# A change to a kernel

A Trainium2 kernel in Tile. Each change is traced through the code before it is run; then its result is given, and at the end why.

## The inputs

From the reference program:

~~~python
D_MODEL = 1024
BATCH = 1
SEQ = 512
DEPTH = 2
N_EVEN = (DEPTH + 1) // 2
N_ODD = DEPTH // 2
POOL_WINDOWS = (2, 4, 8, 16)
N_POOL_GROUPS = len(POOL_WINDOWS)
POOL_DIM = D_MODEL // 2
POOL_GROUP = POOL_DIM // N_POOL_GROUPS
HEAD_DIM = 64
N_HEADS = (D_MODEL // 2) // HEAD_DIM
N_KV_HEADS = 2
GQ = N_HEADS // N_KV_HEADS
Q_DIM = N_HEADS * HEAD_DIM
KV_DIM = N_KV_HEADS * HEAD_DIM
WINDOW = 128
BLOCK = 128
ROPE_THETA = 10000.0
MIX_IN_DIM = POOL_DIM + Q_DIM + 2 * KV_DIM
MIX_OUT_DIM = POOL_DIM + Q_DIM
MAX_POS_OFFSET = 1024
SSM_EXPAND = 2
SSM_D_INNER = SSM_EXPAND * D_MODEL
SSM_HEAD_DIM = 64
SSM_HEADS = SSM_D_INNER // SSM_HEAD_DIM
SSM_GROUPS = 8
SSM_STATE = 128
SSM_CONV = 4
SSM_CHUNK = 128
SSM_CONV_DIM = SSM_D_INNER + 2 * SSM_GROUPS * SSM_STATE
SSM_IN_DIM = SSM_D_INNER + SSM_CONV_DIM + SSM_HEADS
D_FF = 2816
FFN_CONV = 3
NORM_EPS = 1e-6
SSM_NORM_EPS = 1e-5
kernel_name = "hybrid_pool_swa_ssd_convffn"
~~~

The reference program's inputs, by name, type and shape:

~~~text
x: float32 [1, 512, 1024]
positions: int32 [1, 512]
norm_mix: float32 [2, 1024]
norm_ffn: float32 [2, 1024]
norm_final: float32 [1024]
mix_w_in: float32 [1, 1024, 1280]
pool_w: float32 [1, 4, 128, 128]
pool_scale: float32 [1, 512]
attn_sinks: float32 [1, 8]
mix_w_out: float32 [1, 1024, 1024]
ssm_w_in: float32 [1, 1024, 6176]
ssm_conv_w: float32 [1, 4, 4096]
ssm_conv_b: float32 [1, 4096]
ssm_dt_bias: float32 [1, 32]
ssm_A_log: float32 [1, 32]
ssm_D: float32 [1, 32]
ssm_norm: float32 [1, 2048]
ssm_w_out: float32 [1, 2048, 1024]
ffn_w_up: float32 [2, 1024, 5632]
ffn_conv_w: float32 [2, 3, 5632]
ffn_conv_b: float32 [2, 5632]
ffn_w_down: float32 [2, 2816, 1024]
~~~

## The kernel

This version passes the check below. Parts that the changes do not touch are left out, as marked.

~~~python
import math
from contextlib import ExitStack
import numpy as np
import concourse.bacc as bacc
import concourse.bass as bass
import concourse.tile as tile
from concourse import mybir
from concourse._compat import with_exitstack
from concourse.bass_utils import run_bass_kernel_spmd
F32 = mybir.dt.float32
F32R = mybir.dt.float32r
I32 = mybir.dt.int32
# ... lines 13 to 17 left out
P = 128
T = 512
NB = T // P
D = 1024
KD = D // P
# ... lines 23 to 26 left out
GROUPS = 8
POOL_WINDOWS = (2, 4, 8, 16)
EPS = 1e-6
SSM_EPS = 1e-5
C_NMIX = 0
C_NFFN = 16
C_NFIN = 32
C_PSC = 40
C_FW = 44
C_FB = C_FW + 2 * 3 * 44
C_SW = C_FB + 2 * 44
C_SB = C_SW + 4 * 32
C_SNW = C_SB + 32
C_SD = C_SNW + 16
NPAR = C_SD + 16
K_ID = 0
K_TRI = 128
K_ONE = 256
K_MASK = 384
K_INVF = 640
K_CNT = 641
# ... lines 48 to 54 stand in the diff
PI_C2 = 0.0019350051879882812
PI_C3 = 3.0199159795074593e-07
PI_LIM = 3.1415925
@with_exitstack
def trunk_kernel(ctx: ExitStack, tc: tile.TileContext, io):
    nc = tc.nc
    V, A, G, PE = nc.vector, nc.scalar, nc.gpsimd, nc.tensor
    cp = ctx.enter_context(tc.tile_pool(name="cp", bufs=1))
    wp = ctx.enter_context(tc.tile_pool(name="wp", bufs=2))
    sp = ctx.enter_context(tc.tile_pool(name="sp", bufs=2))
    tp = ctx.enter_context(tc.tile_pool(name="tp", bufs=2))
    pp = ctx.enter_context(tc.tile_pool(name="pp", bufs=2, space=PSUM))
    dp = ctx.enter_context(tc.tile_pool(name="dp", bufs=1, space=DRAM))
    uid = [0]
    def nm(s):
        uid[0] += 1
        return f"{s}{uid[0]}"
    def at(tag="A", dt=F32R):
        return sp.tile([P, T], dt, tag="A", name=nm("a"), bufs=16)
    def ct(dt=F32):
        return sp.tile([P, T], dt, tag="C", name=nm("c"), bufs=16)
    def bt(dt=F32R):
        return sp.tile([P, 4, T], dt, tag="B", name=nm("b"), bufs=4)
    def t2(tag, bufs, dt=F32):
        return tp.tile([P, T], dt, tag=tag, name=nm(tag), bufs=bufs)
    def mm():
        return pp.tile([P, T], F32, tag="mm", name=nm("mm"), bufs=4)
    def aux():
        return pp.tile([P, T], F32, tag="aux", name=nm("ax"), bufs=2)
    def yps2():
        return pp.tile([P, 2, T], F32, tag="yp", name=nm("yp"), bufs=1)
    x = cp.tile([P, KD, T], F32, name="x")
    par = cp.tile([P, NPAR], F32, name="par")
    con = cp.tile([P, NCON], F32, name="con")
    row = cp.tile([P, 72], F32, name="row")
    nc.sync.dma_start(par[:, :C_NFFN], io["par"][:, :C_NFFN])
    nc.sync.dma_start(x[:, 0, :], io["xT"][:, 0, :])
    idle = t2("sq", 2)
    V.memset(idle[:], 1.0)
    first = tp.tile([P, 1], F32, tag="first", name="first", bufs=1)
    V.memset(first[:], 1.0)
    A.activation(first[:], first[:], AF.Copy)
    ips = aux()
    for _ in range(WARMUP):
        PE.matmul(ips[:], lhsT=idle[:, P : 2 * P], rhs=idle[:], start=True, stop=True)
    ident = con[:, K_ID : K_ID + P]
    tri = con[:, K_TRI : K_TRI + P]
    swap = con[:, K_ROT : K_ROT + P]
    ones = con[:, K_ONE : K_ONE + P]
    def pc(c):
        return par[:, c : c + 1]
    def load_split(src, kt=8, cols=P):
        w = wp.tile([P, 8, P], F32, tag="w", name=nm("w"), bufs=3)
        h = wp.tile([P, 8, P], F32R, tag="wh", name=nm("wh"), bufs=3)
        l = wp.tile([P, 8, P], F32R, tag="wl", name=nm("wl"), bufs=3)
        nc.sync.dma_start(w[:, :kt, :cols], src)
        A.activation(h[:, :kt, :cols], w[:, :kt, :cols], AF.Copy)
        V.tensor_tensor(out=l[:, :kt, :cols], in0=w[:, :kt, :cols],
                        in1=h[:, :kt, :cols].bitcast(F32), op=ALU.subtract)
        return h, l
    def gemm(ps, ws, kt, rh, rl, first=True, last=True, ts=slice(0, T)):
        h, l = ws
        for k in range(kt):
# ... lines 118 to 123 stand in the diff
                               op0=ALU.mult, op1=ALU.subtract)
    class Stat:
        def __init__(self, count, width=T, lanes=(G,), late=0):
            self.n, self.w, self.lanes, self.late = 0, width, lanes, count - late
            self.parts = []
        def add(self, src):
            w = self.w
            lane = self.n % len(self.lanes)
            self.n += 1
            if len(self.parts) <= lane or self.n > self.late:
                sq = t2("X" if self.n > self.late + 1 else "sacc", 2)
                A.activation(sq[:, :w], src, AF.Square)
                self.parts.append(sq)
            else:
# ... lines 138 to 145 stand in the diff
                    PE.matmul(ps[:, c : c + 1], lhsT=part[:, c * P : (c + 1) * P], rhs=ones[:, 0:1],
                              start=i == 0, stop=i == len(self.parts) - 1)
            sm = tp.tile([P, 4, NB], F32, tag="rt", name=nm("rt"), bufs=2)
            v, s, r, q = (sm[:, i, :nb] for i in range(4))
            V.tensor_scalar(v, ps[:, 0:nb], 1.0 / dim, eps, op0=ALU.mult, op1=ALU.add)
            A.activation(s, v, AF.Sqrt)
            V.reciprocal(r, s)
# ... lines 153 to 167 stand in the diff
        def split(self, k):
            h, l = at(), at()
            split_scaled(x[:, k, :], pc(self.wcol0 + k), h[:], l[:])
            self.hs.append(h[:])
            self.ls.append(l[:])
        def square(self, k):
            self.stat.add(x[:, k, :])
        def tile(self, k):
            self.split(k)
            self.square(k)
    def add_residual(n, ps, rb=None):
        if rb is not None:
            t = t2("p", 3)
            V.tensor_tensor(out=t[:], in0=ps[:], in1=rb[:], op=ALU.mult)
            V.tensor_tensor(out=x[:, n, :], in0=x[:, n, :], in1=t[:], op=ALU.add)
        else:
            V.tensor_tensor(out=x[:, n, :], in0=ps[:], in1=x[:, n, :], op=ALU.add)
    def scaled(ps, rb, out):
        V.tensor_tensor(out=out, in0=ps, in1=rb[:], op=ALU.mult)
    def conv(src, dst, taps, b):
        A.activation(dst, src, AF.Identity, scale=pc(taps[-1]), bias=pc(b))
        for s in range(1, len(taps)):
            V.scalar_tensor_tensor(out=dst[:, s:], in0=src[:, : T - s], scalar=pc(taps[-1 - s]),
                                   in1=dst[:, s:], op0=ALU.mult, op1=ALU.add)
    def finish_out(down, nj, kh, kl):
        H = T // 2
        warm = tp.tile([P, 1], F32, tag="warm", name="warm", bufs=1)
        A.activation(warm[:], ones[:, 0:1], AF.Sqrt)
        ws = []
        for n in range(KD):
            w = wp.tile([P, 8, P], F32, tag="w", name=nm("w"), bufs=3)
            nc.sync.dma_start(w[:, :nj, :], down[n])
            hl = []
            for q in range(2):
                h, l = ((ct(F32R) if n >= KD // 2 else at()).rearrange("p (k m) -> p k m", k=4) for _ in range(2))
                wq = w[:, 4 * q : 4 * q + 4, :]
                A.activation(h, wq, AF.Copy)
                V.tensor_tensor(out=l, in0=wq, in1=h.bitcast(F32), op=ALU.subtract)
                hl.append((h, l))
            ws.append(hl)
        def run(ts):
            w = ts.stop - ts.start
            stat = Stat(KD, w, late=1)
            for n in range(KD):
                ps = mm()
                for q in range(2):
                    gemm(ps[:, :w], ws[n][q], 4, kh[4 * q :], kl[4 * q :], first=q == 0, last=q == 1, ts=ts)
                V.tensor_tensor(out=x[:, n, ts], in0=ps[:, :w], in1=x[:, n, ts], op=ALU.add)
                stat.add(x[:, n, ts])
            return stat
        body, rest = slice(0, H), slice(H, T)
        rb, _ = run(body).finish(D, EPS)
        stat = run(rest)
        for k in range(KD):
            V.scalar_tensor_tensor(out=x[:, k, body], in0=x[:, k, body], scalar=pc(C_NFIN + k),
                                   in1=rb[:, :H], op0=ALU.mult, op1=ALU.mult)
            nc.sync.dma_start(io["out"][k * P : (k + 1) * P, body], x[:, k, body])
        os = [tp.tile([P, 4, H], F32, tag="X", name=nm("o"), bufs=2) for _ in range(2)]
        for k in range(KD):
            A.activation(os[k // 4][:, k % 4, :], x[:, k, rest], AF.Copy, scale=pc(C_NFIN + k))
        pb, _ = stat.finish(D, EPS, copy=False)
        out = io["out"].rearrange("(k p) t -> p k t", p=P)
        for k in range(0, KD, 2):
            o = os[k // 4][:, k % 4 : k % 4 + 2, :]
            V.tensor_tensor(out=o, in0=o, in1=pb[:, :H].unsqueeze(1).to_broadcast([P, 2, H]), op=ALU.mult)
            nc.sync.dma_start(out[:, k : k + 2, rest], o)
    def ffn(layer, cur, nxt):
        rb, _ = cur.stat.finish(D, EPS)
        up, down = io["wup"], io["wdn"]
        for part, (j0, nj) in enumerate(FF_PARTS):
            kh, kl = [], []
            if part % 2 == 0 and layer == 0 or part % 2 == 1 and layer == 1:
                for j in range(nj):
                    kh.append(ct(F32R)[:])
                    kl.append(ct(F32R)[:])
            else:
                for q in range((nj + 3) // 4):
                    h4, l4 = bt(), bt()
                    for i in range(min(4, nj - 4 * q)):
                        kh.append(h4[:, i, :])
                        kl.append(l4[:, i, :])
            for jj in range(nj):
                j = j0 + jj
                cc = []
                for half in range(2):
                    f = half * NF + j
                    ws = load_split(up[layer, f])
                    ps = mm()
                    gemm(ps[:], ws, KD, cur.hs, cur.ls)
                    p = t2("p", 3)
                    scaled(ps[:], rb, p[:])
                    c = t2("acc", 3)
                    w0 = C_FW + layer * 132 + f
                    conv(p[:], c[:], (w0, w0 + 44, w0 + 88), C_FB + layer * 44 + f)
                    cc.append(c)
                u, g = cc
                A.activation(g[:], g[:], AF.Silu)
                V.tensor_tensor(out=u[:], in0=u[:], in1=g[:], op=ALU.mult)
                A.activation(kh[jj], u[:], AF.Copy)
                V.tensor_tensor(out=kl[jj], in0=u[:], in1=kh[jj].bitcast(F32), op=ALU.subtract)
            if part == len(FF_PARTS) - 1 and nxt is None:
                finish_out(down[layer, :, :, j0 : j0 + nj, :], nj, kh, kl)
                return
            for n in range(KD):
                ws = load_split(down[layer, n, :, j0 : j0 + nj, :], nj)
                ps = mm()
                gemm(ps[:], ws, nj, kh, kl)
# ... lines 275 to 281 stand in the diff
        phase, shift, sign = (con[:, K_PH + i : K_PH + i + 1] for i in range(3))
        V.tensor_copy(ang[:], pos[:])
        V.tensor_scalar(ang[:], ang[:], con[:, K_INVF : K_INVF + 1], 0.0, op0=ALU.mult, op1=ALU.add)
        V.tensor_scalar(n[:], ang[:], INV2PI, phase, op0=ALU.mult, op1=ALU.add)
        V.tensor_scalar(n[:], n[:], MAGIC, MAGIC, op0=ALU.add, op1=ALU.subtract)
        V.scalar_tensor_tensor(out=r[:], in0=n[:], scalar=-PI_C1, in1=ang[:], op0=ALU.mult, op1=ALU.add)
        V.scalar_tensor_tensor(out=r[:], in0=n[:], scalar=-PI_C2, in1=r[:], op0=ALU.mult, op1=ALU.add)
        V.scalar_tensor_tensor(out=r[:], in0=n[:], scalar=-PI_C3, in1=r[:], op0=ALU.mult, op1=ALU.add)
# ... lines 290 to 295 stand in the diff
            t = t2("L", 3)
            for head in range(2):
                nc.sync.dma_start(t[64 * head : 64 * head + 64, :], r[64 * half : 64 * half + 64, :])
            res.append(t)
        return res
# ... lines 301 to 331 stand in the diff
                G.tensor_copy(dst[:, :sh], src[:, :sh])
                G.tensor_tensor(out=dst[:, sh:], in0=src[:, sh:], in1=src[:, : T - sh], op=ALU.add)
# ... lines 334 to 381 stand in the diff
            V.tensor_tensor(out=es, in0=row[:, 64:72], in1=m, op=ALU.subtract)
            A.activation(es, es, AF.Exp)
            for i in range(8):
                si = sms[i][:, k0:]
                A.activation(si, si, AF.Exp, bias=neg[:, i : i + 1], accum_out=l[:, i : i + 1])
            V.tensor_tensor(out=l, in0=l, in1=es, op=ALU.add)
            V.reciprocal(r, l)
# ... lines 389 to 435 stand in the diff
        nc.sync.dma_start(wd[:], io["wdt"])
        wn = par[:, C_NMIX + 8 : C_NMIX + 16].unsqueeze(2).to_broadcast([P, KD, NH])
        V.tensor_tensor(out=wd[:], in0=wd[:], in1=wn, op=ALU.mult)
        dfm = mm()
        for k in range(KD):
            q = slice(k % 4 * NH, k % 4 * NH + NH)
            PE.matmul(dfm[q, :], lhsT=wd[:, k, :], rhs=x[:, k, :], start=k < 4, stop=k >= 4)
        dfs = t2("p", 3)
        A.activation(dfs[:], dfm[:], AF.Copy)
        dps = aux()
        for c in range(NB):
            PE.transpose(dps[:, c * P : (c + 1) * P], dfs[:, c * P : (c + 1) * P], ident)
        sd = cp.tile([P, 7, P], F32, name="sd")
        dt, av, acs, dec, dbc, e1, e2 = (sd[:, i, :] for i in range(7))
        def v3(a):
            return a.rearrange("p (c h) -> p c h", h=NH)
        V.reduce_sum(v3(dt), dps.rearrange("p (c q h) -> p c h q", c=NB, q=4), axis=AX.X)
        V.tensor_tensor(out=v3(dt), in0=v3(dt), in1=rt.unsqueeze(2).to_broadcast([P, NB, NH]), op=ALU.mult)
        V.tensor_tensor(out=v3(dt), in0=v3(dt), in1=row[:, 0:NH].unsqueeze(1).to_broadcast([P, NB, NH]),
                        op=ALU.add)
        A.activation(e1, dt, AF.Abs)
        A.activation(e1, e1, AF.Exp, scale=-1.0)
        V.tensor_scalar(e2, e1, 2.0, 0.0, op0=ALU.add, op1=ALU.add)
        V.reciprocal(e2, e2)
        V.tensor_tensor(out=e1, in0=e1, in1=e2, op=ALU.mult)
        V.tensor_tensor(out=e2, in0=e1, in1=e1, op=ALU.mult)
        V.tensor_scalar(av, e2, 1.0 / 17.0, 0.0, op0=ALU.mult, op1=ALU.add)
        for d in (15.0, 13.0, 11.0, 9.0, 7.0, 5.0, 3.0):
            V.scalar_tensor_tensor(out=av, in0=av, scalar=1.0 / d, in1=e2, op0=ALU.add, op1=ALU.mult)
        V.scalar_tensor_tensor(out=av, in0=av, scalar=1.0, in1=e1, op0=ALU.add, op1=ALU.mult)
        V.tensor_scalar(e1, dt, 0.0, 0.0, op0=ALU.max, op1=ALU.add)
        V.scalar_tensor_tensor(out=dt, in0=av, scalar=2.0, in1=e1, op0=ALU.mult, op1=ALU.add)
        ea = tp.tile([P, NH], F32, tag="ea", name="ea", bufs=1)
        A.activation(ea[:], row[:, NH : 2 * NH], AF.Exp)
        V.scalar_tensor_tensor(out=v3(av), in0=v3(dt), scalar=-1.0,
                               in1=ea[:].unsqueeze(1).to_broadcast([P, NB, NH]), op0=ALU.mult, op1=ALU.mult)
        ps = aux()
        PE.matmul(ps[:, 0:P], lhsT=tri, rhs=av, start=True, stop=True)
        PE.matmul(ps[:, P : 2 * P], lhsT=ones, rhs=av, start=True, stop=True)
        PE.matmul(ps[:, 2 * P : 3 * P], lhsT=av, rhs=tri, start=True, stop=True)
        V.tensor_copy(acs, ps[:, 0:P])
        V.tensor_tensor(out=dec, in0=ps[:, P : 2 * P], in1=acs, op=ALU.subtract)
        A.activation(dec, dec, AF.Exp)
        A.activation(dbc, ps[:, P : 2 * P], AF.Exp)
# ... lines 480 to 482 left out
        stat = Stat(16)
        y4 = [bt(F32) for _ in range(4)]
        yv = [y4[i // 4][:, i % 4, :] for i in range(16)]
        def project(t):
            ws = load_split(io["wsi"][t])
            ps = mm()
            gemm(ps[:], ws, KD, cur.hs, cur.ls)
            return ps
        def project_conv(t, dst):
            ps = project(t)
            p = t2("p", 3)
            scaled(ps[:], rb, p[:])
            c = t - 16
            conv(p[:], dst, tuple(C_SW + 32 * i + c for i in range(4)), C_SB + c)
            A.activation(dst, dst, AF.Silu)
        for g in range(GROUPS):
            zs, xs = [], []
            for i in range(2):
                ps = project(2 * g + i)
                z = ct()
                scaled(ps[:], rb, z[:])
                A.activation(z[:], z[:], AF.Silu)
# ... lines 505 to 512 left out
            pb = aux()
# ... lines 514 to 517 left out
            X = tp.tile([P, NB, 4, 64], F32, tag="X", name=nm("X"), bufs=2)
            XD = tp.tile([P, 3, 4, 64], F32, tag="XD", name=nm("XD"), bufs=1)
            dt4, dec4 = (v3(a)[:, :, 4 * g : 4 * g + 4].unsqueeze(3) for a in (dt, dec))
            for t in range(2):
# ... lines 522 to 524 left out
                hs = slice(2 * t, 2 * t + 2)
                V.tensor_tensor(out=X[:, :, hs, :], in0=px.rearrange("p (c h d) -> p c h d", c=NB, h=2),
                                in1=dt4[:, :, hs, :].to_broadcast([P, NB, 2, 64]), op=ALU.mult)
            G.tensor_tensor(out=XD[:], in0=X[:, 0:3], in1=dec4[:, 0:3].to_broadcast([P, 3, 4, 64]),
                            op=ALU.mult)
            pcb = aux()
            for c in range(NB):
                cs = slice(c * P, (c + 1) * P)
                PE.matmul(pcb[:, cs], lhsT=Bt[:, cs], rhs=Ct[:, cs], start=True, stop=True)
            cb = ct()
            V.tensor_tensor(out=cb.rearrange("p (c l) -> p c l", c=NB),
                            in0=pcb.rearrange("p (c l) -> p c l", c=NB),
                            in1=tri.unsqueeze(1).to_broadcast([P, NB, P]), op=ALU.mult)
            Y2 = yps2()
            Y = [Y2[:, t, :] for t in range(2)]
            prev = None
            for c in range(NB):
                cs = slice(c * P, (c + 1) * P)
                h0 = c * NH + 4 * g
                R = tp.tile([P, 4, P], F32, tag="R", name=nm("R"), bufs=3)
                nc.sync.dma_start(R[:], scr[h0 : h0 + 4, :].partition_broadcast(P))
                L = tp.tile([P, 4, P], F32, tag="L", name=nm("L"), bufs=3)
                for r in range(4):
                    V.tensor_scalar(L[:, r, :], R[:, r, :], acs[:, h0 + r : h0 + r + 1], 0.0,
                                    op0=ALU.subtract, op1=ALU.min)
                A.activation(L[:], L[:], AF.Exp)
                V.tensor_tensor(out=L[:], in0=L[:], in1=cb[:, cs].unsqueeze(1).to_broadcast([P, 4, P]),
                                op=ALU.mult)
                if c:
                    A.activation(R[:], R[:], AF.Exp)
                    G.tensor_tensor(out=R[:], in0=R[:], in1=Ct[:, cs].unsqueeze(1).to_broadcast([P, 4, P]),
                                    op=ALU.mult)
                yr = [Y2[(r % 2) * 64 : (r % 2) * 64 + 64, r // 2, cs] for r in range(4)]
                for r in range(4):
                    PE.matmul(yr[r], lhsT=X[:, c, r, :], rhs=L[:, r, :], start=True, stop=c == 0)
                if c:
                    for r in range(4):
                        PE.matmul(yr[r], lhsT=prev[:, r, :], rhs=R[:, r, :], start=False, stop=True)
                if c < NB - 1:
                    pst = aux()[:, :256].rearrange("p (r d) -> p r d", r=4)
                    PE.matmul(pst, lhsT=Bk[:, cs], rhs=XD[:, c], start=True, stop=True)
                    new = tp.tile([P, 4, 64], F32, tag="S", name=nm("S"), bufs=3)
                    if c == 0:
                        V.tensor_copy(new[:], pst)
                    else:
                        for r in range(4):
                            V.scalar_tensor_tensor(out=new[:, r, :], in0=prev[:, r, :],
                                                   scalar=dbc[:, h0 + r : h0 + r + 1], in1=pst[:, r, :],
                                                   op0=ALU.mult, op1=ALU.add)
                    prev = new
            for t in range(2):
                f = 2 * g + t
                V.scalar_tensor_tensor(out=yv[f], in0=xs[t][:], scalar=pc(C_SD + f), in1=Y[t],
                                       op0=ALU.mult, op1=ALU.add)
                V.tensor_tensor(out=yv[f], in0=yv[f], in1=zs[t][:], op=ALU.mult)
                stat.add(yv[f])
        kh, kl = [], []
        for f in range(16):
            h, l = (at(), at()) if f < 8 else (ct(F32R), ct(F32R))
            split_scaled(yv[f], pc(C_SNW + f), h[:], l[:])
            kh.append(h[:])
            kl.append(l[:])
        rb2 = None
        for n in range(KD):
            ps = mm()
            for half in range(2):
                ws = load_split(io["wso"][n, :, 8 * half : 8 * half + 8, :])
                gemm(ps[:], ws, 8, kh[8 * half :], kl[8 * half :], first=half == 0, last=half == 1)
            if rb2 is None:
                rb2, _ = stat.finish(2 * D, SSM_EPS)
# ... lines 595 to 631 stand in the diff
def _constants():
    c = np.zeros((P, NCON), np.float32)
    i = np.arange(P)
    c[:, K_ID : K_ID + P] = np.eye(P)
    c[:, K_TRI : K_TRI + P] = i[:, None] <= i[None, :]
    c[:, K_ROT : K_ROT + P] = np.eye(P)[i ^ 32]
    c[:, K_PH] = np.where(i < 64, 0.25, 0.0)
    c[:, K_PH + 1] = np.where(i < 64, 0.5 * math.pi, 0.0)
    c[:, K_PH + 2] = np.where((i >= 64) & (i % 64 < 32), -1.0, 1.0)
    c[:, K_ONE : K_ONE + P] = 1.0
    rel = i[:, None] + P - np.arange(2 * P)[None, :]
    c[:, K_MASK : K_MASK + 256] = np.where((rel >= 0) & (rel < P), 0.0, -1e30)
    inv = (10000.0 ** (-np.arange(0, 64, 2) / 64.0)).astype(np.float32)
    c[:, K_INVF] = inv[i % 32]
    t = np.arange(16)
    for g, w in enumerate(POOL_WINDOWS):
        c[:, K_CNT + 16 * g : K_CNT + 16 * (g + 1)] = w / np.minimum(t + 1, w)
    return c
def _tiled(w):
    k, n = w.shape
    return np.ascontiguousarray(w.reshape(k // P, P, n // P, P).transpose(2, 1, 0, 3))
def _cols(v):
    return v.reshape(-1, P).T
def _layout(i):
    i = {k: np.asarray(v) for k, v in i.items()}
    a = {}
    a["xT"] = np.ascontiguousarray(i["x"][0].T.reshape(KD, P, T).transpose(1, 0, 2))
    a["pos"] = np.ascontiguousarray(i["positions"].reshape(1, T))
# ... lines 660 to 662 left out
    a["wmi"] = _tiled(i["mix_w_in"][0][:, cols])
    wmo = _tiled(i["mix_w_out"][0][np.concatenate([np.arange(512), 512 + qcols])])
    a["wmo"] = np.ascontiguousarray(wmo.reshape(4, 2, P, 2, 4, P).transpose(3, 0, 2, 1, 4, 5).reshape(2, 4, P, 8, P))
    a["poolw"] = np.ascontiguousarray(i["pool_w"][0].transpose(1, 0, 2))
    wsi = i["ssm_w_in"][0]
    a["wsi"] = _tiled(wsi[:, : 6144])
    a["wdt"] = np.ascontiguousarray(wsi[:, 6144:].reshape(KD, P, NH).transpose(1, 0, 2))
# ... lines 670 to 672 left out
    par = [_cols(i["norm_mix"]), _cols(i["norm_ffn"]), _cols(i["norm_final"]), _cols(i["pool_scale"]),
           _cols(i["ffn_conv_w"]), _cols(i["ffn_conv_b"]), _cols(i["ssm_conv_w"]), _cols(i["ssm_conv_b"]),
           _cols(i["ssm_norm"]), _cols(np.repeat(i["ssm_D"].reshape(-1), 64))]
    a["par"] = np.ascontiguousarray(np.concatenate(par, axis=1))
    a["row"] = np.concatenate([i["ssm_dt_bias"].reshape(-1), i["ssm_A_log"].reshape(-1),
                               i["attn_sinks"].reshape(-1)]).reshape(1, 72)
    a["con"] = _constants()
    return a
def kernel(**inputs):
    arrays = _layout(inputs)
    nc = bacc.Bacc("TRN2", target_bir_lowering=False, num_devices=1)
    io = {k: nc.dram_tensor(k, v.shape, mybir.dt.from_np(v.dtype), kind="ExternalInput").ap()
          for k, v in arrays.items()}
    io["out"] = nc.dram_tensor("out", (D, T), F32, kind="ExternalOutput").ap()
    with tile.TileContext(nc, schedule_with_timeline_sim=True) as tc:
        trunk_kernel(tc, io)
    r = run_bass_kernel_spmd(nc, [arrays], core_ids=[0])
    return np.ascontiguousarray(r.results[0]["out"].T)[None]
~~~

## The check

Each version is built for the chip and then run in the instruction-level simulator with its race detector on. The run must end, and the outputs must be finite and agree with the reference within bounds. A version can fail by a data race, a semaphore race, a deadlock, NaN or inf, wrong values, a read of memory that it has not written, or a refusal by the build. The simulator fills memory that was never written with NaN and refuses most reads of bytes that still belong to an earlier tile. Tile gives a tile its slot at its first write; tiles of one tag take their slots in the order in which the code first writes them, while other ready work may be reordered; a deadlock over slots is found when the kernel is built. The race detector takes semaphore waits and drains, with what follows from them, as order. Queue order serves between TensorE's matmuls and transposes, except in the row-tile case below; on another engine it does not order a compute instruction's write after an earlier compute instruction's read, whatever the distance. It also counts as data races, when nothing orders them, two engines on one PSUM bank and 32-partition quadrant, reads included; two matmuls from different row tiles of one tiling mode into one bank and quadrant; and two Pool instructions in which different Q7 cores both read or both write the same 16 partitions, the cores being counted from each operand's start partition. A wait on an engine's compute instruction covers its earlier compute instructions. Most reads of SBUF or PSUM bytes last written under another tensor's name are refused, padding included.

## Change 1, to the kernel above

~~~diff
--- before.py
+++ after.py
@@ -48,7 +48,12 @@
 K_PH = K_CNT + 64
 K_ROT = K_PH + 3
 NCON = K_ROT + P
+PE_ENGINE = mybir.EngineType.PE
 WARMUP = 3
+HURRY = 3000
+SCORES_AT = ((56, 62), (66, 70), (75, 79), (88, 92))
+ATTEND_AT = ((84,), (94, 97), (100, 103), (106, 109))
+POOL_AT = (89, 85, 81, 76)
 INV2PI = 1.0 / (2.0 * math.pi)
 MAGIC = 12582912.0
 PI_C1 = 6.28125
@@ -118,6 +123,39 @@
             PE.matmul(ps, lhsT=h[:, k, :], rhs=rh[k][:, ts], start=first and k == 0, stop=False)
             PE.matmul(ps, lhsT=h[:, k, :], rhs=rl[k][:, ts], start=False, stop=False)
             PE.matmul(ps, lhsT=l[:, k, :], rhs=rh[k][:, ts], start=False, stop=last and k == kt - 1)
+    class Line:
+        def __init__(self, start=0):
+            self.n, self.steps, self.sides = start, [], []
+        def product(self, ws, kt, hs, ls, done, part=lambda w: w):
+            got = {}
+            def step(k):
+                if k == 0:
+                    got["ps"], got["ws"] = mm(), [part(w) for w in ws()]
+                gemm(got["ps"][:], [w[:, k : k + 1, :] for w in got["ws"]], 1, hs[k:], ls[k:],
+                     first=k == 0, last=k == kt - 1)
+                if k == kt - 1:
+                    done(got["ps"])
+            self.steps += [(lambda k=k: step(k)) for k in range(kt)]
+        def at(self, pos, fn):
+            self.sides.append((pos, len(self.sides), fn))
+        def run(self):
+            todo = sorted(self.sides, key=lambda s: s[:2])
+            for i, step in enumerate(self.steps):
+                while todo and todo[0][0] <= self.n + i:
+                    todo.pop(0)[2]()
+                step()
+            for _, _, fn in todo:
+                fn()
+    def ahead(loads):
+        ready = []
+        def more():
+            if loads:
+                ready.append(loads.pop(0)())
+        more()
+        def take():
+            more()
+            return ready.pop(0)
+        return take
     def split_scaled(src, wcol, h, l):
         A.activation(h, src, AF.Copy, scale=wcol)
         V.scalar_tensor_tensor(out=l, in0=src, scalar=wcol, in1=h.bitcast(F32),
@@ -138,8 +176,8 @@
                 sq, acc = t2("sq", 2), self.parts[lane]
                 A.activation(sq[:, :w], src, AF.Square)
                 self.lanes[lane].tensor_tensor(out=acc[:, :w], in0=acc[:, :w], in1=sq[:, :w], op=ALU.add)
-        def finish(self, dim, eps, copy=True):
-            w, nb = self.w, self.w // P
+        def sums(self, dim, eps):
+            nb = self.w // P
             ps = aux()
             for c in range(nb):
                 for i, part in enumerate(self.parts):
@@ -153,15 +191,21 @@
             V.scalar_tensor_tensor(out=q, in0=r, scalar=-0.5, in1=r, op0=ALU.mult, op1=ALU.mult)
             V.tensor_tensor(out=q, in0=q, in1=v, op=ALU.mult)
             V.scalar_tensor_tensor(out=r, in0=q, scalar=1.5, in1=r, op0=ALU.add, op1=ALU.mult)
+            return r
+        def spread(self, r, copy=True):
+            w, nb = self.w, self.w // P
             pb = aux()
             for c in range(nb):
                 PE.matmul(pb[:, c * P : (c + 1) * P], lhsT=r[:, c : c + 1].to_broadcast([P, P]), rhs=ident,
                           start=True, stop=True)
             if not copy:
-                return pb, r
+                return pb
             rb = t2("rb", 1)
             A.activation(rb[:, :w], pb[:, :w], AF.Copy)
-            return rb, r
+            return rb
+        def finish(self, dim, eps, copy=True):
+            r = self.sums(dim, eps)
+            return self.spread(r, copy), r
     class Next:
         def __init__(self, wcol0, lanes=(G,)):
             self.wcol0, self.stat, self.hs, self.ls = wcol0, Stat(KD, lanes=lanes), [], []
@@ -275,7 +319,7 @@
                 add_residual(n, ps)
                 if part == len(FF_PARTS) - 1:
                     nxt.tile(n)
-    def rope_tables(rb):
+    def rope_angles():
         pos = t2("p", 3, I32)
         nc.sync.dma_start(pos[:], io["pos"].partition_broadcast(P))
         ang, n, r = t2("acc", 3), t2("p", 3), t2("L", 3)
@@ -290,6 +334,8 @@
         V.tensor_scalar(r[:], r[:], shift, PI_LIM, op0=ALU.add, op1=ALU.min)
         V.tensor_scalar(r[:], r[:], -PI_LIM, 0.0, op0=ALU.max, op1=ALU.add)
         A.activation(r[:], r[:], AF.Sin, scale=sign)
+        return r
+    def rope_tables(r, rb):
         V.tensor_tensor(out=r[:], in0=r[:], in1=rb[:], op=ALU.mult)
         res = []
         for half in range(2):
@@ -301,31 +347,51 @@
     def mixer(cur, nxt, first_ps):
         poolw = tp.tile([P, 4, P], F32, tag="R", name="poolw", bufs=3)
         nc.sync.dma_start(poolw[:], io["poolw"])
-        rb, rt = cur.stat.finish(D, EPS)
         hp, lp, ha, la = bt(), bt(), bt(), bt()
-        def project(t):
-            if t < len(first_ps):
-                return first_ps[t]
-            ps = mm()
-            gemm(ps[:], load_split(io["wmi"][t]), KD, cur.hs, cur.ls)
-            return ps
-        def unrotated(t):
-            ps = project(t)
+        line = Line(2 * KD)
+        take = ahead([lambda t=t: load_split(io["wmi"][t]) for t in (2, 3, 4, 5, 9, 8, 7, 6)]
+                     + [lambda h=h, n=n: load_split(io["wmo"][h, n]) for h in range(2) for n in range(4)])
+        scale, tables, ub, po = {}, [], {}, {}
+        def unrotated(ps):
             f, s = ct(), ct()
             A.activation(f[:], ps[:], AF.Copy)
             for b in range(4):
                 G.dma_start(s[32 * b : 32 * b + 32, :], f[32 * (b ^ 1) : 32 * (b ^ 1) + 32, :])
             return f, s
         def rotate(f, s):
+            cos, sin = tables
             G.tensor_tensor(out=f[:], in0=f[:], in1=cos[:], op=ALU.mult)
             V.tensor_tensor(out=s[:], in0=s[:], in1=sin[:], op=ALU.mult)
             V.tensor_tensor(out=f[:], in0=f[:], in1=s[:], op=ALU.add)
-            return f
-        def pool(g, w):
-            ps = project(6 + g)
-            ub = ct()
-            scaled(ps[:], rb, ub[:])
-            src = ub
+        raw = [unrotated(first_ps[0])]
+        vf = t2("p", 3)
+        vt = tp.tile([P, 3, 4, 64], F32, tag="XD", name="vt", bufs=1).rearrange("p a b c -> p (a b c)")
+        A.activation(vf[:], first_ps[1][:], AF.Copy)
+        angles = rope_angles()
+        def sums():
+            scale["rt"] = cur.stat.sums(D, EPS)
+        def spread():
+            scale["rb"] = cur.stat.spread(scale["rt"])
+            tables.extend(rope_tables(angles, scale["rb"]))
+            rotate(*raw[0])
+        def values():
+            pv = aux()
+            for c in range(NB):
+                PE.transpose(pv[:, c * P : (c + 1) * P], vf[:, c * P : (c + 1) * P], ident)
+            for c in range(NB):
+                A.activation(vt[:, c * P : (c + 1) * P], pv[:, c * P : (c + 1) * P], AF.Copy,
+                             scale=scale["rt"][:, c : c + 1])
+        def query(ps):
+            raw.append(unrotated(ps))
+            if tables:
+                rotate(*raw[-1])
+            else:
+                late.append(raw[-1])
+        late = []
+        def pooled(g, ps):
+            ub[g] = t2("R", 3) if g >= 2 else t2("L", 3) if g else ct()
+            scaled(ps[:], scale["rb"], ub[g][:])
+            src = ub[g]
             for m in range(g + 1):
                 sh = 1 << m
                 dst = t2("acc", 3)
@@ -334,48 +400,38 @@
                 src = dst
             V.tensor_tensor(out=src[:, :16], in0=src[:, :16],
                             in1=con[:, K_CNT + 16 * g : K_CNT + 16 * (g + 1)], op=ALU.mult)
-            V.scalar_tensor_tensor(out=ub[:], in0=src[:], scalar=1.0 / w, in1=ub[:],
+            V.scalar_tensor_tensor(out=ub[g][:], in0=src[:], scalar=1.0 / POOL_WINDOWS[g], in1=ub[g][:],
                                    op0=ALU.mult, op1=ALU.subtract)
-            po = aux()
-            PE.matmul(po[:], lhsT=poolw[:, g, :], rhs=ub[:], start=True, stop=True)
-            split_scaled(po[:], pc(C_PSC + g), hp[:, g, :], lp[:, g, :])
-        raw = [unrotated(0)]
-        ps = project(1)
-        vf, vt = t2("p", 3), ct()
-        A.activation(vf[:], ps[:], AF.Copy)
-        raw += [unrotated(t) for t in range(2, 6)]
-        cos, sin = rope_tables(rb)
-        k, *q = [rotate(*r) for r in raw]
-        for g in range(2):
-            pool(g, POOL_WINDOWS[g])
-        pv = aux()
-        for c in range(NB):
-            PE.transpose(pv[:, c * P : (c + 1) * P], vf[:, c * P : (c + 1) * P], ident)
-        for c in range(NB):
-            A.activation(vt[:, c * P : (c + 1) * P], pv[:, c * P : (c + 1) * P], AF.Copy, scale=rt[:, c : c + 1])
+        def pool_map(g):
+            ps = aux()
+            PE.matmul(ps[:], lhsT=poolw[:, g, :], rhs=ub[g][:], start=True, stop=True)
+            split_scaled(ps[:], pc(C_PSC + g), hp[:, g, :], lp[:, g, :])
         mask = con[:, K_MASK : K_MASK + 256]
-        def scores(n):
+        blocks = []
+        def scores(n, jj):
+            if jj == 0:
+                blocks.append(({}, tp.tile([P, 5, 8], F32, tag="st", name=nm("st"), bufs=3)))
+            sms, st = blocks[n]
             k0 = 0 if n else P
             keys = slice(n * P + k0 - P, (n + 1) * P)
-            sms = {}
-            st = tp.tile([P, 5, 8], F32, tag="st", name=nm("st"), bufs=3)
-            for jj in range(2):
-                ss = [mm().rearrange("p (j k) -> p j k", j=2) for _ in range(2)]
+            ss = yps2().rearrange("p s (j k) -> p s j k", j=2)
+            for j in range(2):
+                for p in range(2):
+                    rows = slice(64 * p, 64 * p + 64)
+                    PE.matmul(ss[:, p, j, k0:], lhsT=raw[1 + 2 * jj + j][0][rows, n * P : (n + 1) * P],
+                              rhs=raw[0][0][rows, keys], start=True, stop=True)
+            for p in range(2):
+                sm = (t2("p", 3) if n == 2 and jj else ct()).rearrange("p (j k) -> p j k", j=2)
                 for j in range(2):
-                    for p in range(2):
-                        rows = slice(64 * p, 64 * p + 64)
-                        PE.matmul(ss[p][:, j, k0:], lhsT=q[2 * jj + j][rows, n * P : (n + 1) * P],
-                                  rhs=k[rows, keys], start=True, stop=True)
-                for p in range(2):
-                    sm = ct().rearrange("p (j k) -> p j k", j=2)
-                    for j in range(2):
-                        i = 4 * p + 2 * jj + j
-                        V.tensor_tensor_reduce(out=sm[:, j, k0:], in0=ss[p][:, j, k0:], in1=mask[:, k0:],
-                                               scale=0.125, scalar=row[:, 64 + i : 65 + i], op0=ALU.add,
-                                               op1=ALU.max, accum_out=st[:, 0, i : i + 1])
-                        sms[i] = sm[:, j, :]
-            return sms, st
-        def soften(n, sms, st):
+                    i = 4 * p + 2 * jj + j
+                    V.tensor_tensor_reduce(out=sm[:, j, k0:], in0=ss[:, p, j, k0:], in1=mask[:, k0:],
+                                           scale=0.125, scalar=row[:, 64 + i : 65 + i], op0=ALU.add,
+                                           op1=ALU.max, accum_out=st[:, 0, i : i + 1])
+                    sms[i] = sm[:, j, :]
+            if jj:
+                soften(n)
+        def soften(n):
+            sms, st = blocks[n]
             k0 = 0 if n else P
             m, neg, l, es, r = (st[:, i, :] for i in range(5))
             V.tensor_scalar(neg, m, -1.0, 0.0, op0=ALU.mult, op1=ALU.add)
@@ -389,47 +445,73 @@
             for i in range(8):
                 si = sms[i][:, k0:]
                 G.tensor_scalar(si, si, r[:, i : i + 1], 0.0, op0=ALU.mult, op1=ALU.add)
-        def attend(n, sms):
-            k0 = 0 if n else P
+        def turn(n, i):
+            c0 = (0 if n else P) + i * P
+            pt = yps2()
+            for h in range(8):
+                PE.transpose(pt[:, h // 4, (h % 4) * P : (h % 4 + 1) * P], blocks[n][0][h][:, c0 : c0 + P], ident)
+            pT = tp.tile([P, 2, T], F32, tag="X", name=nm("pT"), bufs=2)
+            with tc.high_priority(offset=HURRY):
+                A.activation(pT[:], pt[:], AF.Copy)
+            po[n, i] = pT
+        def weigh(n, i):
             kbs = ([n - 1] if n else []) + [n]
-            o = aux()
-            for i, kb in enumerate(kbs):
-                c0 = k0 + i * P
-                pt = yps2()
-                for h in range(8):
-                    PE.transpose(pt[:, h // 4, (h % 4) * P : (h % 4 + 1) * P], sms[h][:, c0 : c0 + P], ident)
-                pT = tp.tile([P, 2, T], F32, tag="X", name=nm("pT"), bufs=2)
-                A.activation(pT[:], pt[:], AF.Copy)
-                for p in range(2):
-                    PE.matmul(o[p * 64 : p * 64 + 64, :], lhsT=vt[:, kb * P + p * 64 : kb * P + p * 64 + 64],
-                              rhs=pT[:, p, :], start=i == 0, stop=i == len(kbs) - 1)
+            if i == 0:
+                po[n] = aux()
+            o, kb = po[n], kbs[i]
+            for p in range(2):
+                PE.matmul(o[p * 64 : p * 64 + 64, :], lhsT=vt[:, kb * P + p * 64 : kb * P + p * 64 + 64],
+                          rhs=po[n, i][:, p, :], start=i == 0, stop=i == len(kbs) - 1)
+            if i < len(kbs) - 1:
+                return
             o4 = o.rearrange("p (j t) -> p j t", j=4)
             hh, ll = ha[:, :, n * P : (n + 1) * P], la[:, :, n * P : (n + 1) * P]
-            A.activation(hh, o4, AF.Copy)
-            V.tensor_tensor(out=ll, in0=o4, in1=hh.bitcast(F32), op=ALU.subtract)
-        def out_half(half, n2, h, l):
-            ws = load_split(io["wmo"][half, n2])
-            for i in range(2):
-                ps = mm()
-                gemm(ps[:], [w[:, 4 * i : 4 * i + 4, :] for w in ws], 4,
-                     [h[:, j, :] for j in range(4)], [l[:, j, :] for j in range(4)])
-                add_residual(2 * n2 + i, ps)
-                if half:
-                    nxt.tile(2 * n2 + i)
-        blocks = [scores(0)]
-        for n in range(NB):
-            if n + 1 < NB:
-                blocks.append(scores(n + 1))
-            soften(n, *blocks[n])
-            if n:
-                attend(n - 1, blocks[n - 1][0])
-        attend(NB - 1, blocks[NB - 1][0])
-        for g in range(2, 4):
-            pool(g, POOL_WINDOWS[g])
-        for n2 in range(4):
-            out_half(0, n2, hp, lp)
-        for n2 in range(4):
-            out_half(1, n2, ha, la)
+            with tc.high_priority(offset=HURRY):
+                A.activation(hh, o4, AF.Copy)
+                V.tensor_tensor(out=ll, in0=o4, in1=hh.bitcast(F32), op=ALU.subtract)
+        for j in range(4):
+            line.product(take, KD, cur.hs, cur.ls, query)
+        for g in range(3, -1, -1):
+            line.product(take, KD, cur.hs, cur.ls, lambda ps, g=g: pooled(g, ps))
+        pair, first = {}, {}
+        def out_ws(half, n):
+            if n % 2 == 0:
+                pair[half] = take()
+            return [w[:, n % 2 * 4 : n % 2 * 4 + 4, :] for w in pair[half]]
+        def first_step(j, n):
+            if j == 3:
+                first[n] = mm(), out_ws(0, n)
+            ps, ws = first[n]
+            gemm(ps[:], [w[:, j : j + 1, :] for w in ws], 1, [hp[:, j, :]], [lp[:, j, :]], first=j == 3, last=j == 0)
+            if j == 0:
+                add_residual(n, ps)
+        line.steps += [(lambda j=j, n=n: first_step(j, n)) for j in range(3, -1, -1) for n in range(4)]
+        for n in range(4, KD):
+            line.product(lambda n=n: out_ws(0, n), 4, [hp[:, j, :] for j in range(4)],
+                         [lp[:, j, :] for j in range(4)], lambda ps, n=n: add_residual(n, ps))
+        def last(n, ps):
+            add_residual(n, ps)
+            nxt.tile(n)
+        for n in range(KD):
+            line.product(lambda n=n: out_ws(1, n), 4, [ha[:, j, :] for j in range(4)],
+                         [la[:, j, :] for j in range(4)], lambda ps, n=n: last(n, ps))
+        def rotate_late():
+            for r in late:
+                rotate(*r)
+        line.at(22, sums)
+        line.at(34, values)
+        line.at(36, spread)
+        line.at(36, rotate_late)
+        for n, places in enumerate(SCORES_AT):
+            for jj, pos in enumerate(places):
+                line.at(pos, lambda n=n, jj=jj: scores(n, jj))
+        for g, pos in enumerate(POOL_AT):
+            line.at(pos, lambda g=g: pool_map(g))
+        for n, places in enumerate(ATTEND_AT):
+            for i, pos in enumerate(places):
+                line.at(pos, lambda n=n, i=i: turn(n, i))
+                line.at(pos + 3, lambda n=n, i=i: weigh(n, i))
+        line.run()
     def ssm(cur, nxt):
         rb, rt = cur.stat.finish(D, EPS)
         wd = wp.tile([P, KD, NH], F32, tag="w", name="wd", bufs=3)
@@ -595,37 +677,38 @@
             add_residual(n, ps, rb2)
             nxt.tile(n)
     st = [Next(C_NMIX), Next(C_NFFN), Next(C_NMIX + 8), Next(C_NFFN + 8)]
-    raw, halves, first_ps = [], [], [mm(), mm()]
-    for t in range(2):
-        raw.append(wp.tile([P, 8, P], F32, tag="w", name=nm("w"), bufs=3))
-        halves.append([wp.tile([P, 8, P], F32R, tag=tag, name=nm(tag), bufs=3) for tag in ("wh", "wl")])
-    for k in range(KD):
-        if k:
-            nc.sync.dma_start(x[:, k, :], io["xT"][:, k, :])
-        if k in (0, 1, 3, 4):
-            i = (0, 1, 3, 4).index(k)
-            t, ks = i % 2, slice(4 * (i // 2), 4 * (i // 2) + 4)
-            nc.sync.dma_start(raw[t][:, ks, :], io["wmi"][t][:, ks, :])
-    for k in range(KD):
-        if k % 4 == 0:
-            ks = slice(k, k + 4)
+    with tc.manual_schedule(engines={PE_ENGINE}):
+        raw, halves, first_ps = [], [], [mm(), mm()]
+        for t in range(2):
+            raw.append(wp.tile([P, 8, P], F32, tag="w", name=nm("w"), bufs=3))
+            halves.append([wp.tile([P, 8, P], F32R, tag=tag, name=nm(tag), bufs=3) for tag in ("wh", "wl")])
+        for k in range(KD):
+            if k:
+                nc.sync.dma_start(x[:, k, :], io["xT"][:, k, :])
+            if k in (0, 1, 3, 4):
+                i = (0, 1, 3, 4).index(k)
+                t, ks = i % 2, slice(4 * (i // 2), 4 * (i // 2) + 4)
+                nc.sync.dma_start(raw[t][:, ks, :], io["wmi"][t][:, ks, :])
+        for k in range(KD):
+            if k % 4 == 0:
+                ks = slice(k, k + 4)
+                for t in range(2):
+                    (h, l), w = halves[t], raw[t]
+                    if t:
+                        A.activation(h[:, ks, :], w[:, ks, :], AF.Copy)
+                    else:
+                        V.tensor_copy(h[:, ks, :], w[:, ks, :])
+                    V.tensor_tensor(out=l[:, ks, :], in0=w[:, ks, :], in1=h[:, ks, :].bitcast(F32), op=ALU.subtract)
+            st[0].split(k)
             for t in range(2):
-                (h, l), w = halves[t], raw[t]
-                if t:
-                    A.activation(h[:, ks, :], w[:, ks, :], AF.Copy)
-                else:
-                    V.tensor_copy(h[:, ks, :], w[:, ks, :])
-                V.tensor_tensor(out=l[:, ks, :], in0=w[:, ks, :], in1=h[:, ks, :].bitcast(F32), op=ALU.subtract)
-        st[0].split(k)
-        for t in range(2):
-            gemm(first_ps[t][:], [w[:, k : k + 1, :] for w in halves[t]], 1, st[0].hs[k:], st[0].ls[k:],
-                 first=k == 0, last=k == KD - 1)
-    for k in range(KD):
-        st[0].square(k)
-    nc.sync.dma_start(con[:], io["con"])
-    nc.sync.dma_start(par[:, C_NFFN:], io["par"][:, C_NFFN:])
-    nc.sync.dma_start(row[:], io["row"].partition_broadcast(P))
-    mixer(st[0], st[1], first_ps)
+                gemm(first_ps[t][:], [w[:, k : k + 1, :] for w in halves[t]], 1, st[0].hs[k:], st[0].ls[k:],
+                     first=k == 0, last=k == KD - 1)
+        for k in range(KD):
+            st[0].square(k)
+        nc.sync.dma_start(con[:], io["con"])
+        nc.sync.dma_start(par[:, C_NFFN:], io["par"][:, C_NFFN:])
+        nc.sync.dma_start(row[:], io["row"].partition_broadcast(P))
+        mixer(st[0], st[1], first_ps)
     ffn(0, st[1], st[2])
     ssm(st[2], st[3])
     ffn(1, st[3], None)
~~~

### Trace

1. Hunks in order.
   - Constants: `PE_ENGINE`, `HURRY`, `SCORES_AT`, `ATTEND_AT`, `POOL_AT`.
   - `Line` (positions and side calls) and `ahead` (weight prefetch over tags w, wh, wl).
   - `finish` is split into `sums` (aux, rt) and `spread` (aux, rb).
   - `rope_angles` (tags p, acc, L) is separated from `rope_tables`.
   - `mixer` is rewritten. Scores move from mm to yp, `vt` from C to XD, `ub` to R, L or C, and two score tiles to p. Four mm accumulators stay open together in the first output half.
   - The prologue and `mixer` run under `tc.manual_schedule(engines={PE_ENGINE})`, so TensorE keeps code order.

2. Positions. `Line(2 * KD)` starts at 16. Four queries of 8 steps take 16..47. Pools g=3,2,1,0 take 48..79, with done calls at 55, 63, 71 and 79. `first_step` takes 80..95: j=3 at 80..83, j=2 at 84..87, j=1 at 88..91, j=0 at 92..95. Outputs n=4..7 take 96..111 and the second half 112..143. A side call at a position runs before the step of that position.

3. Are producers placed before TensorE readers in code order? `sums` at 22 sets `scale["rt"]`, `values` at 34 reads it, and `spread` at 36 sets `rb` and the tables. Queries end at 23, 31, 39 and 47. The first two go to `late`, and `rotate_late` (also 36, added after `spread`) rotates them. The last two find tables and rotate at once. Scores start at 56, when `raw[0..4]` are all rotated. `pooled` first needs `rb` at 55.

4. Pool maps: `POOL_AT` puts g=3 at 76 (ub at 55), g=2 at 81 (ub at 63), g=1 at 85 (ub at 71), g=0 at 89 (ub at 79). The readers of `hp[:, j, :]` start at 80, 84, 88 and 92. Each write precedes its read.

5. Attention: `soften(n)` follows the second score call, at 62, 70, 79 and 92. Turns are 84; 94, 97; 100, 103; 106, 109. Weighs come three later, the last at 112, before step 112 reads `ha`. At 97 `weigh(1,0)` was added before `turn(1,1)`, so pT is consumed before the next is made. X holds two pT tiles, enough.

6. Tag C, 16 slots, could block. Ten f and s tiles come first; each s is freed by `rotate`, leaving five f tiles. Blocks 0 and 1 add 4 each and block 2 adds 2, because its jj=1 uses p. That is 15; `ub[0]` at 79 makes 16, exactly full. `scores(3,0)` at 88 needs two: the transposes of `turn(0,0)` at 84, earlier on TensorE, free block 0's four. The count is then 12, plus 2 is 14, plus 2 at 92 is 16. The f tiles are not needed back, so no cycle arises.

7. Tag p, 3 slots: `vf`, `pos` and `n` fill it. `pos` and `n` end in the angles and `vf` at 34. The two score tiles at 79 then fit. `add_residual` without `rb` takes no p. Tag L: r, cos, sin, then `ub[1]` at 71 after r's copies to cos and sin. Tag R: poolw, `ub[3]`, `ub[2]` make three. Tag acc: g=3 needs four dst tiles, and the first is freed once the second has been formed from it. Tag st: the fourth block at 88 needs st of block 0, whose last use is in `soften(0)`.

8. Weights, 3 slots per tag. Loads number 16 and takes number 8+4+4=16; the order 9,8,7,6 matches pools 3..0, since tile 6+g belongs to g. At 80 and 82 the takes leave h0n0 and h0n1 held to 95, with h0n2 loading into the third slot, which the g=0 pool freed at 79. At 96 the take asks for h0n3; h0n0 ended at 93. No instruction waits on a later TensorE step.

9. PSUM tags: mm has 4 banks, aux 2, yp 2, total 8. The four open accumulators at 80..95 need all mm banks; their predecessors are the four pool tiles, read by `scaled`. The last needs `ub[0]`, for which step 6 found a slot. Nothing else uses mm until 96, when `add_residual(0)` from 92 releases a bank. Aux: `po[1]` stays open 97..100 and no other aux is taken there; `pool_map(0)` at 89 was the last other user.

10. Row tiles: scores use rows 0..63 and 64..127. Is one bank hit by both? `ss[:, p, j, k0:]` puts p=0 in the first bank and p=1 in the second, 256 fp32 per j, two j per 2 KiB. Each bank sees one row tile. DVE reads bank p after its last matmul, while TensorE may still write the other bank. The next yp tile waits for release. Two `start=True` groups in one bank clear bits only; neither accumulates further.

11. The open groups of `first_step` lie in four separate banks, start at j=3 and stop at j=0, so no clear crosses. In `weigh`, p selects partitions 0..63 or 64..127 of one bank, so quadrants are disjoint and an i=0 start clears only its own, as the Trainium skill's PSUM page states for zero regions.

12. Values: `vt` is 768 wide, 512 written and read. For n=0, k0=128 in write, exp, scale and transpose alike, so unwritten columns stay unread. The index i=4p+2jj+j matches `raw[1 + 2 * jj + j]` and `pt[:, h // 4, ...]`. `out_ws` picks half n%2 of the 8-row tile, equal to the old `2 * n2 + i`. x gets both halves before `nxt.tile`.

13. Operands: tensor_tensor_reduce has one PSUM input and one SBUF input. GpSimd touches only SBUF here. In `weigh`, `ll` reads `hh`, so the DVE read of the o bank follows the ACT read, and the raised priority does not remove that dependency. `finish` still returns a pair, `copy=False` included. No new SBUF tag or larger shape appears.

14. The Python scoping holds: `late`, `first` and `po` are bound before `line.run()`, and integer and tuple keys in `po` do not collide. The `manual_schedule` and `high_priority` calls are builder features whose internals are not printed.

15. Weighing: the riskiest point is a slot cycle under the fixed TensorE order. Tag C reaches exactly 16, closed by `turn` at 84 ahead of scores at 88. mm at 80..95 is closed by the scores having moved to `yps2()`. No fault was found; the remaining doubt is the builder's handling of the manual order. The forecast is a pass.

Verdict before the run: it passes the check (chance of passing: 83 in 100).

### Result

The version passed the check. It also gave the right result on a Trainium2 chip.

## Why change 1 passed

A near version deadlocked:

~~~text
DeadlockException: Deadlock detected!
Tile w182_1059 (needed by I-1062, InstDMACopy from kernel.py::115) is waiting for a slot of tag 'w' of pool 'wp' (bufs=3); all of that tag's slots are held by w140_786, w159_919, w169_982.
Tile c125_703 (needed by I-704, InstCustomDveAnt from kernel.py::426) is waiting for a slot of tag 'C' of pool 'sp' (bufs=16); all of that tag's slots are held by c100_553, c101_583, c111_615, c112_618, c114_638, c115_641, c116_671, c42_234, c45_242, c56_302, c62_340, c73_410, c79_451, c92_514, c93_517, c99_550.
[cut]
~~~

From that version to this one:

~~~diff
--- before.py
+++ after.py
@@ -53,5 +53,5 @@
 HURRY = 3000
 SCORES_AT = ((56, 62), (66, 70), (75, 79), (88, 92))
-ATTEND_AT = ((84,), (95, 98), (102, 105), (108, 111))
+ATTEND_AT = ((84,), (94, 97), (100, 103), (106, 109))
 POOL_AT = (89, 85, 81, 76)
 INV2PI = 1.0 / (2.0 * math.pi)
@@ -365,5 +365,6 @@
             V.tensor_tensor(out=f[:], in0=f[:], in1=s[:], op=ALU.add)
         raw = [unrotated(first_ps[0])]
-        vf, vt = t2("p", 3), ct()
+        vf = t2("p", 3)
+        vt = tp.tile([P, 3, 4, 64], F32, tag="XD", name="vt", bufs=1).rearrange("p a b c -> p (a b c)")
         A.activation(vf[:], first_ps[1][:], AF.Copy)
         angles = rope_angles()
@@ -389,5 +390,5 @@
         late = []
         def pooled(g, ps):
-            ub[g] = ct()
+            ub[g] = t2("R", 3) if g >= 2 else t2("L", 3) if g else ct()
             scaled(ps[:], scale["rb"], ub[g][:])
             src = ub[g]
@@ -421,5 +422,5 @@
                               rhs=raw[0][0][rows, keys], start=True, stop=True)
             for p in range(2):
-                sm = ct().rearrange("p (j k) -> p j k", j=2)
+                sm = (t2("p", 3) if n == 2 and jj else ct()).rearrange("p (j k) -> p j k", j=2)
                 for j in range(2):
                     i = 4 * p + 2 * jj + j
~~~

The tightest place is tag `C` with 16 slots under the fixed TensorE order. Here the rotated f tiles take 5, blocks 0 and 1 take 8, `scores(2, 0)` takes 2 and `ub[0]` takes 1, which is 16. The next request, `scores(3, 0)` at 88, follows the last read of block 0 by `turn(0, 0)` at 84.

The near version also kept `vt`, every `ub[g]` and all block 2 tiles in `C`. Its message lists 16 holders. Counting the names in code order gives f: c42, c56, c62, c73, c79; `vt`: c45; blocks 0 and 1: c92, c93, c99, c100, c111, c112, c114, c115; `ub[2]`: c101; `ub[1]`: c116. `ub[3]` is already gone. The waiting c125 is then the first tile of `scores(2, 0)` at 75.

The next C slot would come from `pool_map(2)` at 81. TensorE first meets `scores(2, 1)` at 79, whose `yps2()` has one buffer, still unread because its reader waits for c125. That yp link is likely, as the message is cut; the wait for w182 is likely a consequence. `vt` in XD, `ub[1]` to `ub[3]` in L and R, and `(t2("p", 3) if n == 2 and jj else ct())` remove the shortage. The rule of slots by first write, with a build-time deadlock, comes from the check's statement and the message.

The trace in hindsight. Step 6 decided it, naming tag `C` and the release by `turn(0,0)` at 84 before `scores(3,0)` at 88.

One count there is false: "then 12, plus 2 is 14, plus 2 at 92 is 16". `pool_map(0)` at 89 is the last reader of `ub[0]`, and `scores(3, 0)` at 88 is the last reader of the f tiles `raw[1]` and `raw[2]`, so 13 are needed at 92; the peak of 16 is at 79. Step 8 also says that h0n0 and h0n1 are both held to 95; only h0n1 is, since h0n0 is last read at 93, as the end of that step says.

Step 13 left unsaid that `vt` borrows the single XD slot; its last read is `weigh` at 112, and `ssm` takes XD afterwards.

Steps 14 and 15 rested on the unprinted working of `manual_schedule` and `high_priority`. The result settles that the build accepts this order and these slots.

To carry over. When a change fixes one engine's order, count each tag's live tiles at every position and check that the read which frees the next slot comes before any step on that engine that needs the waiting tile's first write.
